# A change to a kernel

A Trainium2 kernel in raw Bass. Each change is traced through the code before it is run; then its result is given, and at the end why.

## The inputs

From the reference program:

~~~python
D_MODEL = 1024
BATCH = 1
SEQ = 512
DEPTH = 2
A_HEAD_DIM = 64
A_Q_HEADS = 8
A_KV_HEADS = 2
WINDOW = 128
ROPE_THETA = 10000.0
B_HEADS = 4
B_HEAD_DIM = 128
B_CONV = 4
B_CHUNK = 64
LRU_WIDTH = D_MODEL
LRU_BLOCKS = 4
LRU_CONV = 4
LRU_C = 8.0
D_FF = 4 * D_MODEL
A_Q_W = A_Q_HEADS * A_HEAD_DIM
A_KV_W = A_KV_HEADS * A_HEAD_DIM
B_W = B_HEADS * B_HEAD_DIM
HYB_SPLITS = (A_Q_W, A_KV_W, A_KV_W, 3 * B_W, B_W, B_HEADS, B_HEADS)
HYB_PROJ = A_Q_W + 2 * A_KV_W + 4 * B_W + 2 * B_HEADS
MIX_W = A_Q_W + B_W
N_HYB = (DEPTH + 1) // 2
N_REC = DEPTH // 2
DN_ALPHA = (2 * DEPTH) ** 0.25
DN_BETA = (8 * DEPTH) ** -0.25
LN_EPS = 1e-5
NORM_EPS = 1e-6
HEAD_DIM = 64
A_GROUPS = ((128, 1), (512, 4), (2048, 16))
A_HEADS_PER_GROUP = 4
A_HEADS = A_HEADS_PER_GROUP * len(A_GROUPS)
A_WIDTH = A_HEADS * HEAD_DIM
B_HEADS_2 = D_MODEL // HEAD_DIM
B_WIDTH = B_HEADS_2 * HEAD_DIM
N_A = DEPTH // 2
N_B = DEPTH - N_A
D_FF_2 = 2816
CONV_W = 3
ROPE_DIM = HEAD_DIM // 4
BLK = 128
def setup_inputs(seed=0):
    out = dict(first_inputs(seed))
    for name, value in second_inputs(seed + 1).items():
        if name != "x":
            out[name + "_2"] = value
    return out
def setup_inputs(seed=0):
    import zlib
    import numpy as np
    out = dict(_drawn_inputs(seed))
    spreads = {}
    factors = {'hyb_sinks': 26.336,
     'hyb_a_log': 3.104,
     'hyb_norm_w': 23.337,
     'rec_b_a': 51.386,
     'rec_b_x': 8.0,
     'conv_b_2': 4.932}
    for name, (base, spread) in spreads.items():
        noise = np.random.default_rng([zlib.crc32(name.encode()), seed]).standard_normal(out[name].shape)
        drawn = base * np.exp(spread * noise) if base else spread * noise
        out[name] = __import__('jax').numpy.asarray(drawn.astype(out[name].dtype))
    for name, factor in factors.items():
        out[name] = (out[name] * factor).astype(out[name].dtype)
    return out
~~~

## The kernel

This version passes the check below. Parts that the changes do not touch are left out, as marked.

~~~python
import numpy as np
import concourse.bass as bass
from concourse import mybir
from contextlib import ExitStack
F = mybir.dt.float32
R = mybir.dt.float32r
B16 = mybir.dt.bfloat16
ACT = mybir.ActivationFunctionType
ALU = mybir.AluOpType
AXX = mybir.AxisListType.X
T = 512
ALPHA = 4 ** 0.25
NRAW, NW = 3, 4
VEC_SIZES = [
    ("ln1g", 16), ("ln1b", 16), ("ln2g", 16), ("ln2b", 16), ("ng", 64), ("kvn", 8),
    ("hcw", 48), ("hnw", 1), ("sink", 8), ("alog", 1), ("dtb", 1),
    ("rcw", 32), ("rcb", 8), ("rba", 8), ("rbx", 8), ("lam", 8),
    ("bf", 1), ("fcw", 264), ("fcb", 88),
# ... lines 19 to 25 left out
SMALL = ["ident", "onesd", "ones", "rot1", "rot2", "causal"]
C0 = [("cos", 512), ("sin", 512), ("mi", 128), ("ms", 128), ("lv", 896), ("sel", 512), ("slide", 256)]
C2 = [("cos", 512), ("sin", 512), ("dil1", 256), ("dil3", 128), ("sel2", 256)]
def places(parts):
    at, out = 0, {}
    for name, k in parts:
        out[name] = (at, k)
# ... lines 33 to 38 stand in the diff
        out = []
        for q in range(4):
            out += [(f"w1_{l}", q * 8 + m, 8) for m in range(8)]
            out += [(f"w2_{l}", q * 8 + m, 8) for m in range(8)]
        return out
    def ffn(l):
        out = []
        for q, n in enumerate((8, 8, 6)):
            out += [(f"up_{l}", 2 * (q * 8 + i) + s, 8) for i in range(n) for s in range(2)]
            out += [(f"dn{n}_{l}", (q * 8 if n == 8 else 0) + m, n) for m in range(8)]
        return out
    plan += mlp(0)
    plan += [("rin", i, 8) for i in range(8)] + [("rwg", i, 8) for i in range(4)]
    plan += [("rin", i, 8) for i in range(8, 16)]
    plan += [("rwo", i, 8) for i in range(8)]
# ... lines 54 to 60 stand in the diff
class Signal:
    def __init__(self, sem):
        self.sem, self.n, self.value = sem, 0, {}
    def at(self, key, by=1):
        self.n += by
        self.value[key] = self.n
        return self.sem, by
class Lane:
    def __init__(self, e):
        self.e, self.met = e, {}
    def wait_ge(self, signal, key):
        if self.e is COUNT:
            return
        value = signal.value[key]
        if self.met.get(signal, 0) < value:
            self.met[signal] = value
            self.e.wait_ge(signal.sem, value)
class Count:
    def then_inc(self, sem, by):
        return self
# ... lines 81 to 86 left out
def build_program(nc, D):
    with ExitStack() as ctx:
        def sb(name, shape, dt=F):
            return ctx.enter_context(nc.sbuf_tensor(name, shape, dt))
        signals = []
        def signal(name):
            signals.append(Signal(ctx.enter_context(nc.semaphore("s_" + name))))
            return signals[-1]
# ... lines 95 to 97 left out
        X = sb("X", [128, 8, T])
        with nc.sbuf_tensor("XH", [128, 8, T], R) as XH, nc.sbuf_tensor("XL", [128, 8, T], R) as XL:
            pass
        XF = sb("XF", [128, 16, T])
        Y = sb("Y", [128, 8, T])
        TM = sb("TM", [128, 8, T])
        VEC = sb("VEC", [128, NVEC])
        CST = sb("CST", [128, len(SMALL) * 128])
        COL = sb("COL", [128, 256])
        identb = sb("IDB", [128, 128], B16)[:, :]
        causal = sb("CSL", [128, 128], B16)[:, :]
        with nc.sbuf_tensor("H", [128, 32, T], R) as H:
            pass
        AR = sb("AR", [128, 32, T])
        PS = [ctx.enter_context(nc.psum_tensor(f"ps{i}", [128, T], F)) for i in range(8)]
        cst = {n: CST[:, 128 * i:128 * i + 128] for i, n in enumerate(SMALL)}
        ident, ones, onesd = cst["ident"], cst["ones"], cst["onesd"]
        EPS5, EPS6 = COL[:, 254:255], COL[:, 255:256]
        S1, S2, RS = TM[:, 0, :], TM[:, 1, :], TM[:, 2, :]
        XHS, XLS = [XH[:, k, :] for k in range(8)], [XL[:, k, :] for k in range(8)]
        Yf = Y[:, :, :].rearrange("p a b -> p (a b)")
        ARf = AR[:, :, :].rearrange("p a b -> p (a b)")
        at0, n0 = places(C0)
        at2, n2 = places(C2)
        def vec(name, i=0, n=1, lo=0, hi=128):
            a = VEC_AT[name] + i
            return VEC[lo:hi, a:a + n]
        def c_of(base, at, name, lo=0, hi=128):
            a, k = at[name]
            return base[lo:hi, a:a + k]
        def c0(name, lo=0, hi=128):
            return c_of(Yf, at0, name, lo, hi)
        def c2(name, lo=0, hi=128):
            return c_of(ARf[:, 18 * T:], at2, name, lo, hi)
        def f32(ap):
            return ap.bitcast(F)
        def sl(i):
            return AR[:, i, :]
        def run(steps, n=None):
            while n is None or n > 0:
                if next(steps, "end") == "end":
                    break
                n = None if n is None else n - 1
        PLAN = plan_units()
        UNIT = {}
        for u, (name, at, kb) in enumerate(PLAN):
# ... lines 144 to 153 left out
        w_hi, w_lo, unit_done = signal("w_hi"), signal("w_lo"), signal("unit")
        def load_weights(sp, g):
# ... lines 156 to 162 left out
            if g >= NRAW:
                _, _, _, _, before, m = GROUPS[g - NRAW]
                sp.wait_ge(w_lo, before + m - 1)
            sp.e.dma_start(dst, src).then_inc(*raw[g % NRAW].at(g, 16))
        def split_hi(act, upto):
            for u in range(act.units, min(upto, len(PLAN))):
                (g, k), n, s = GROUP_OF[u], PLAN[u][2] * 128, u % NW
                if u == 0:
                    act.wait_ge(raw_first, 0)
                else:
                    act.wait_ge(raw[g % NRAW], g)
                if u >= NW:
                    act.wait_ge(unit_done, u - NW)
                act.e.activation(WH[:, s, 0:n], RAW[:, g % NRAW, k, 0:n], ACT.Copy).then_inc(*w_hi.at(u))
            act.units = max(act.units, min(upto, len(PLAN)))
        def split_lo(dve, upto):
            for u in range(dve.units, min(upto, len(PLAN))):
                (g, k), n, s = GROUP_OF[u], PLAN[u][2] * 128, u % NW
                dve.wait_ge(w_hi, u)
                dve.e.tensor_tensor(WL[:, s, 0:n], RAW[:, g % NRAW, k, 0:n], f32(WH[:, s, 0:n]),
                                    ALU.subtract).then_inc(*w_lo.at(u))
            dve.units = max(dve.units, min(upto, len(PLAN)))
        def split_for(split, lane, us, i, beside=0):
            if i == 0 and beside:
                split(lane, us[0] + NW)
            split(lane, us[i] + NW + (1 if i < beside else 0))
        def claim(pe, b):
            for taken, key in pe.until.pop(b, []):
                pe.wait_ge(taken, key)
# ... lines 192 to 197 left out
        def unit(pe, u, b, xh, xl, ready, fill=None):
            kb = PLAN[u][2]
            claim(pe, b)
            pe.wait_ge(w_lo, u)
            for k in range(kb):
                pe.wait_ge(*ready[k])
                mm = three(pe, PS[b][:, :], u, k, xh[k], xl[k], k == 0, k == kb - 1)
                if k == kb - 1:
                    mm.then_inc(*unit_done.at(u))
                if fill:
                    fill(k)
        def beside(pe, us, banks, xh, xl, ready):
            kb = PLAN[us[0]][2]
            for k in range(kb):
                for u, b in zip(us, banks):
                    if k == 0:
                        claim(pe, b)
                        pe.wait_ge(w_lo, u)
                    pe.wait_ge(*ready[k])
                    mm = three(pe, PS[b][:, :], u, k, xh[k], xl[k], k == 0, k == kb - 1)
                    if k == kb - 1:
                        mm.then_inc(*unit_done.at(u))
                    if (k, u) != (kb - 1, us[-1]):
                        yield
        def unit_tok(pe, us, banks, ready, strided, fill=None):
# ... lines 223 to 229 left out
            for t in range(4):
                c = w * (t % (4 // n))
                out = PS[banks[t * n // 4]][:, c:c + w]
                for k in range(8):
# ... lines 234 to 238 left out
                    mm = pe.e.matmul(out, XL[:, k, tk], wh, start=False, stop=False)
                    if n == 2 and t == 3 and k == 7:
                        mm.then_inc(*unit_done.at(us[0]))
                    mm = pe.e.matmul(out, XH[:, k, tk], wl, start=False, stop=k == 7)
                    if t == 3 and k == 7:
                        mm.then_inc(*unit_done.at(us[-1]))
                    if fill and k % 2:
                        fill(4 * t + k // 2)
        def busy(pe, n):
            for _ in range(n):
                pe.e.matmul(PS[7][:, 0:128], ident, ident, start=True, stop=True)
        def ready_of(stage, n=8):
            return [(x_lo, (stage, k)) for k in range(n)]
        x_in = [signal(f"x_in{m}") for m in range(8)]
        c_vec, c_cst, c_c0, c_c2 = signal("c_vec"), signal("c_cst"), signal("c_c0"), signal("c_c2")
        eps_set, const_b = signal("eps"), signal("const_b")
        x_hi, x_lo, x_mix, x_norm = signal("x_hi"), signal("x_lo"), signal("x_mix"), signal("x_norm")
        ev_act, ev_dve, act_own, dve_own = signal("ev_act"), signal("ev_dve"), signal("act_own"), signal("dve_own")
        st_sq, st_s2, st_s1, st_s1d, st_sum = [signal("st_" + n) for n in ("sq", "s2", "s1", "s1d", "sum")]
        st_m2, st_var, st_r = signal("st_m2"), signal("st_var"), signal("st_r")
        ln_c, ln_p, rs_sq, rs_sum = signal("ln_c"), signal("ln_p"), signal("rs_sq"), signal("rs_sum")
        gate_act, gate_dve, gate_pool = signal("gate_act"), signal("gate_dve"), signal("gate_pool")
        cv_act, cv_dve = signal("cv_act"), signal("cv_dve")
        rp_in, rp_rot, rp_sin, rp_cos, rp_out = [signal("rp_" + n) for n in ("in", "rot", "sin", "cos", "out")]
        nm_sq, nm_sum, nm_ln, nm_rs, nm_out = [signal("nm_" + n) for n in ("sq", "sum", "ln", "rs", "out")]
        at_s, at_mx, at_m, at_x, at_r, at_n = [signal("at_" + n) for n in ("s", "mx", "m", "x", "r", "n")]
        at_t, at_e, at_o, at_out = [signal("at_" + n) for n in ("t", "e", "o", "out")]
# ... lines 266 to 272 stand in the diff
            act.wait_ge(*ready)
            if m == 0:
                if n:
                    act.wait_ge(st_r, n - 1)
                act.e.activation(S2, y, ACT.Square).then_inc(*st_sq.at((n, 0)))
# ... lines 278 to 280 left out
            act.e.activation(TM[:, 6 + m % 2, :], y, ACT.Square).then_inc(*st_sq.at((n, m)))
        def stat_dve(dve, n, m, y, mean):
            if m:
# ... lines 284 to 286 left out
                dve.e.tensor_tensor(S2, S2, TM[:, 6 + m % 2, :], ALU.add).then_inc(*st_s2.at((n, m)))
            if mean and m == 7:
                dve.wait_ge(st_s1, (n, 6))
                dve.e.tensor_tensor(S1, S1, y, ALU.add).then_inc(*st_s1d.at(n))
        def stat_pool(pool, n, m, y, ready):
            if m == 7:
                return
            pool.wait_ge(*ready)
# ... lines 295 to 331 left out
        LN = [("ln1", 0, ("hwo",), "mlp0"), ("ln2", 0, ("mlp", 0, 3), "rin"),
# ... lines 333 to 344 left out
        def layer_norm_dve(dve, n):
            _, _, mix, stage = LN[n]
            stats_end_dve(dve, n)
            for i in range(10):
# ... lines 349 to 354 left out
                if 0 <= m and n < 3:
                    dve.wait_ge(x_norm, (n, m))
                    dve.e.tensor_tensor(XL[:, m, :], X[:, m, :], f32(XH[:, m, :]), ALU.subtract).then_inc(*x_lo.at((stage, m)))
        def layer_norm_pool(pool, n):
            for i in range(8):
                t = TM[:, 3 + i % 3, :]
                pool.wait_ge(ln_c, (n, i))
                pool.wait_ge(st_r, n)
                pool.e.tensor_tensor(t, t, RS, ALU.mult).then_inc(*ln_p.at((n, i)))
        def layer_norm_act(act, n):
            name, l, _, stage = LN[n]
            stats_end_act(act, n, True)
            for m in range(8):
                t = TM[:, 3 + m % 3, :]
                g, b = vec(name + "g", 8 * l + m), vec(name + "b", 8 * l + m)
                act.wait_ge(ln_p, (n, m))
                if n < 3:
                    act.wait_ge(unit_done, UNIT[READ_BEFORE[stage]][-1])
                    act.e.activation(XH[:, m, :], t, ACT.Identity, bias=b, scale=g).then_inc(*x_hi.at((stage, m)))
                act.e.activation(X[:, m, :], t, ACT.Identity, bias=b, scale=g).then_inc(*x_norm.at((n, m)))
                if n == 3:
                    act.wait_ge(x_norm, (n, m))
                    if m > 1:
                        act.wait_ge(rs_sum, ("ln", m - 2))
                    act.e.activation(TM[:, 6 + m % 2, :], X[:, m, :], ACT.Square).then_inc(*rs_sq.at(("ln", m)))
            if n == 3:
# ... lines 381 to 387 stand in the diff
                    if i > 2:
                        dve.wait_ge(x_lo, (stage, i - 3))
                    dve.wait_ge(st_r, r)
                    dve.wait_ge(*X_FROM[stage][i])
                    dve.e.scalar_tensor_tensor(TM[:, 3 + i % 3, :], X[:, i, :], vec(gname, gi + i), RS,
                                               ALU.mult, ALU.mult).then_inc(*ln_c.at((stage, i)))
                m = i - 2
                if 0 <= m:
                    dve.wait_ge(x_hi, (stage, m))
                    dve.e.tensor_tensor(XL[:, m, :], TM[:, 3 + m % 3, :], f32(XH[:, m, :]),
                                        ALU.subtract).then_inc(*x_lo.at((stage, m)))
        def rms_apply_act(act, stage):
            for m in range(8):
                act.wait_ge(unit_done, UNIT[LAST_OF_XH[stage]][-1])
                act.wait_ge(ln_c, (stage, m))
                act.e.activation(XH[:, m, :], TM[:, 3 + m % 3, :], ACT.Copy).then_inc(*x_hi.at((stage, m)))
        def rms_add_dve(dve, n, gi, on_pool, each=None):
            for i in range(10):
                if i < 8:
                    t = TM[:, 3 + i % 3, :]
                    dve.wait_ge(st_r, n)
                    if i > 2:
                        dve.wait_ge(*X_ADDED[n][i - 3])
                    dve.e.scalar_tensor_tensor(t, Y[:, i, :], vec("ng", gi + i), RS, ALU.mult, ALU.mult).then_inc(*ln_c.at((n, "y", i)))
                    if i not in on_pool:
                        dve.wait_ge(ln_c, (n, "y", i))
                        dve.e.tensor_tensor(X[:, i, :], X[:, i, :], t, ALU.add).then_inc(*x_mix.at((("add", n), i)))
                if each and i > 1:
                    each(i - 2)
        def rms_add_pool(pool, n, on_pool):
            for i in on_pool:
                pool.wait_ge(ln_c, (n, "y", i))
# ... lines 420 to 426 stand in the diff
                pe.wait_ge(rs_sq, (n, m))
                pe.e.matmul(PS[6][:, :], onesd, TM[:, 6 + m % 2, :], start=m == 0, stop=m == 7).then_inc(*rs_sum.at((n, m)))
            busy(pe, 12)
            pe.until[6] = [(st_r, (n, "x"))]
        def rms_squares_act(act, n, m):
            act.wait_ge(*X_ADDED[n][m])
            if m > 1:
                act.wait_ge(rs_sum, (n, m - 2))
            act.e.activation(TM[:, 6 + m % 2, :], X[:, m, :], ACT.Square).then_inc(*rs_sq.at((n, m)))
        def rms_end_act(act, n):
            act.wait_ge(rs_sum, (n, 7))
            act.wait_ge(ln_c, (n, "y", 7))
            rstd_act(act, RS, PS[6][:, :], 1.0, EPS6, ("rstd", n, "x")).then_inc(*st_r.at((n, "x")))
        def rms_add_on_pe(pe, n, stage):
            steps = beside(pe, UNIT[stage][:3], (0, 1, 2), XHS, XLS, ready_of(stage))
            claim(pe, 6)
            for m in range(8):
                run(steps, 3 if m < 7 else None)
                pe.wait_ge(rs_sq, (n, m))
                pe.e.matmul(PS[6][:, :], onesd, TM[:, 6 + m % 2, :], start=m == 0, stop=m == 7).then_inc(*rs_sum.at((n, m)))
            pe.until[6] = [(st_r, (n, "x"))]
        def rms_add_on_dve(dve, n, gi, gj, stage):
            def low(m):
                dve.wait_ge(x_hi, (stage, m))
# ... lines 451 to 503 left out
        def softplus_act(act, own, out, x, tmp, ready):
            u, w, l, d = tmp
            act.wait_ge(*ready)
            act.e.activation(u, x, ACT.Abs).then_inc(*gate_act.at((own, "abs")))
            yield
            act.wait_ge(gate_act, (own, "abs"))
            act.e.activation(u, u, ACT.Exp, scale=-1.0).then_inc(*gate_act.at((own, "exp")))
            yield
            yield
            act.wait_ge(gate_dve, (own, "w"))
            act.e.activation(l, w, ACT.Ln).then_inc(*gate_act.at((own, "ln")))
            yield
            for _ in range(6):
                yield
        def softplus_dve(dve, own, out, x, tmp):
# ... lines 519 to 555 left out
        def rope_act(act, key, u, b, dst, scale, view=lambda bank: bank):
# ... lines 557 to 567 left out
        class Attention:
            def __init__(self, tag, jobs, sbanks, tbanks, lse=False):
                self.tag, self.jobs, self.sbanks, self.tbanks, self.lse = tag, jobs, sbanks, tbanks, lse
            def scores(self, i):
                return PS[self.sbanks[i % len(self.sbanks)]][:, 0:self.jobs[i]["nk"]]
            def turned(self, i):
                return PS[self.tbanks[i % len(self.tbanks)]]
        def acol(i, k):
            return COL[:, 8 * (i % 3) + k:8 * (i % 3) + k + 1]
        def attention_pe(pe, a, out_free):
            tag, jobs, ns, nt = a.tag, a.jobs, len(a.sbanks), len(a.tbanks)
            n = len(jobs)
            def scores(i):
                j = jobs[i]
                nk, w = j["nk"], j["mask"].shape[1]
# ... lines 583 to 590 left out
            for i in range(n + 3):
                t = i - 2
                if 0 <= t < n:
# ... lines 594 to 599 left out
                    for x in range(nb):
                        mm = pe.e.transpose(a.turned(t)[:, 128 * x:128 * x + 128], TM[:, t % 3, 128 * x:128 * x + 128], ident)
# ... lines 602 to 645 left out
        def attention_act(act, a, then):
            tag, jobs, n = a.tag, a.jobs, len(a.jobs)
            for i in range(n + 3):
                t = i - 2
                if 0 <= t < n:
                    nk = jobs[t]["nk"]
                    if t > 1:
                        act.wait_ge(at_o, (tag, t - 2))
                    act.wait_ge(at_t, (tag, t))
                    act.e.activation(TM[:, 3 + t % 2, 0:nk], a.turned(t)[:, 0:nk], ACT.Copy).then_inc(*at_e.at((tag, t)))
                if i < n:
                    j = jobs[i]
                    if i > 2:
                        act.wait_ge(at_t, (tag, i - 3))
                    act.wait_ge(at_m, (tag, i))
                    exp = act.e.activation(TM[:, i % 3, 0:j["nk"]], a.scores(i), ACT.Exp, bias=acol(i, 0), accum_out=acol(i, 1))
                    if "sink" in j:
                        exp = act.e.activation(acol(i, 2), j["sink"], ACT.Exp, bias=acol(i, 0))
                    exp.then_inc(*at_x.at((tag, i)))
                if 0 <= i - 3 < n:
                    then(i - 3)
                yield
        def mix_out_pe(pe, name, n, nk, banks, ahead=None):
# ... lines 669 to 901 left out
        AHEAD_BANKS = {"hwo": (4, 5, 6), "woa": (4, 5, 6), "wob": (3, 4, 5)}
        QKV, Z, QA = [sl(i) for i in range(12)], [sl(12 + i) for i in range(4)], [sl(16 + i) for i in range(4)]
        KA, VA, GR, BR = sl(20), sl(21), sl(22), sl(23)
# ... lines 905 to 1230 left out
            dve.e.tensor_tensor(c_, P, e_, ALU.mult).then_inc(*did.at("at"))
# ... lines 1232 to 1253 left out
                dve.e.tensor_tensor(f_, f_, P, ALU.subtract).then_inc(*did.at(("T", lv)))
# ... lines 1255 to 1267 left out
                    dve.e.tensor_copy(sn, P[:, 128:256]).then_inc(*did.at(("S", c)))
# ... lines 1269 to 1271 left out
                    dve.e.scalar_tensor_tensor(sn, so, gl[:, c:c + 1], P[:, 128:256], ALU.mult, ALU.add).then_inc(*did.at(("S", c)))
# ... lines 1273 to 1325 left out
            def out_free(i):
                j = window_jobs[i]["j"]
                if j:
                    pe.wait_ge(x_lo, ("hwo", j - 1))
                else:
                    claim(pe, 7)
# ... lines 1332 to 1343 left out
            def then(i):
                j = window_jobs[i]["j"]
                if i % 8 == 7:
                    act.wait_ge(at_o, ("win", i))
                    act.e.activation(XH[:, j, :], PS[7][:, :], ACT.Copy).then_inc(*x_hi.at(("hwo", j)))
# ... lines 1349 to 1351 left out
            def then(i):
                j = window_jobs[i]["j"]
                if i % 8 == 7:
                    dve.wait_ge(x_hi, ("hwo", j))
                    dve.e.tensor_tensor(XL[:, j, :], PS[7][:, :], f32(XH[:, j, :]), ALU.subtract).then_inc(*x_lo.at(("hwo", j)))
# ... lines 1357 to 1526 left out
        DQ, DK, DV = [sl(i) for i in range(6)], [sl(6 + i) for i in range(6)], [sl(12 + i) for i in range(6)]
        LC, NM = COL[:, 32:80], COL[:, 80:128]
# ... lines 1529 to 1540 left out
        QKV_UNITS = qkv_units()
# ... lines 1542 to 1549 left out
        DIL = [(0, (0, 1)), (0, (2, 3)), (1, (0, 1)), (1, (2, 3))] + [(jb, (0, 1, 2, 3)) for jb in range(2, 6)]
# ... lines 1551 to 1571 left out
        def dil_col(base, d, hp, n, count=1):
# ... lines 1573 to 1700 left out
        def v_pair_act(act, dst, us, banks):
            act.wait_ge(unit_done, us[1])
            if us[0] % NW > us[1] % NW:
                dst = dst[::-1]
            for i, b in enumerate(banks):
                src = PS[b][:, :].rearrange("p (t n c) -> p t n c", t=2, n=2)
                for n in range(2):
                    v = act.e.activation(dst[n][:, 256 * i:256 * i + 256].rearrange("p (t c) -> p t c", t=2), src[:, :, n, :], ACT.Copy)
            v.then_inc(*ev_act.at(us[1]))
        def dil_exp_act(act, d):
            blocks, _ = dil_blocks(d)
            for hp in range(2):
# ... lines 1713 to 1715 left out
                for n, cols, *_ in blocks:
                    e = act.e.activation(dil_p(d, hp)[:, cols], PS[4 + hp][:, cols], ACT.Exp,
                                         bias=dil_col(NM, d, hp, n), accum_out=dil_col(LC, d, hp, n))
# ... lines 1719 to 1760 left out
        def dil_max_dve(dve, d):
            jb, ns = DIL[d]
            blocks, width = dil_blocks(d)
            for hp in range(2):
# ... lines 1765 to 1768 left out
                else:
                    dve.e.reduce_max(dil_col(NM, d, hp, ns[0], len(ns)), PS[4 + hp][:, :].rearrange("p (a b) -> p a b", a=len(ns)),
                                     AXX, negate=True).then_inc(*dl_m.at((d, hp)))
        def dilated_in_dve(dve):
            us0 = UNIT["qkv"]
            def rope(i):
                _, _, what, jb = QKV_UNITS[i]
# ... lines 1776 to 1845 left out
        def dilated_mix_pe(pe):
            pe.until[4], pe.until[5], pe.until[6] = [[(dl_r, ("sum", g))] for g in range(3)]
            ahead = beside(pe, UNIT["woa"][:3], AHEAD_BANKS["woa"], XHS[:6], XLS[:6], ready_of("woa", 6))
            for jb in range(6):
# ... lines 1850 to 1857 left out
                for d in [d for d in range(8) if DIL[d][0] == jb]:
                    for n, cols, q, k, k0 in dil_blocks(d)[0]:
                        nb = (cols.stop - cols.start) // 128
                        for x in range(nb):
                            for hp in range(2):
                                lo = 64 * hp
                                pe.wait_ge(dl_e, (d, hp))
                                c = k0 + x
                                mm = pe.e.matmul(PS[b][lo:lo + 64, q], DV[jb][:, 128 * c + lo:128 * c + lo + 64],
# ... lines 1867 to 1877 left out
        def dilated_mix_act(act):
            def take(jb):
                act.wait_ge(dl_o, jb)
                act.e.activation(apart(DQ[jb], jb), beside4(PS[jb % 2][:, :], jb), ACT.Copy).then_inc(*dl_v.at(jb))
            take(0)
            for jb in range(6):
# ... lines 1884 to 1888 left out
                act.e.activation(XH[:, jb, :], DQ[jb], ACT.Copy).then_inc(*x_hi.at(("woa", jb)))
                if jb == 2:
                    split_hi(act, UNIT["woa"][0] + NW)
        def dilated_mix_dve(dve):
            for jb in range(6):
                dve.wait_ge(dl_w, jb)
                dve.wait_ge(dl_v, jb)
                dve.e.tensor_tensor(DQ[jb], DQ[jb], PS[2 + jb % 2][:, :], ALU.mult).then_inc(*dl_y.at(jb))
                dve.wait_ge(x_hi, ("woa", jb))
# ... lines 1898 to 2051 stand in the diff
            mix_out_pe(pe, "hwo", 0, 8, AHEAD_BANKS["hwo"], hybrid_mix_pe(pe))
            layer_norm_pe(pe, 0)
            mlp_pe(pe, 0)
            layer_norm_pe(pe, 1)
            recurrent_pe(pe)
# ... lines 2057 to 2061 left out
            mix_y_pe(pe, "woa", 4, 6, dilated_mix_pe(pe))
            stats_end_pe(pe, 4, False)
            rms_add_on_pe(pe, 4, "up_0")
# ... lines 2065 to 2073 left out
        def scalar_engine(act):
# ... lines 2075 to 2086 left out
            rms_apply_act(act, "qkv")
            dilated_in_act(act)
            dilated_mix_act(act)
            mix_y_act(act, "woa", 4, 6)
            stats_end_act(act, 4, False)
            rms_add_on_act(act, 4, 16, "up_0")
            ffn_act(act, 0, 5)
            stats_end_act(act, 5, False)
# ... lines 2095 to 2101 stand in the diff
            stats_end_act(act, 6, False)
            rms_add_on_act(act, 6, 48, "up_1")
            ffn_act(act, 1, 7)
            stats_end_act(act, 7, False)
        def vector_engine(dve):
# ... lines 2107 to 2109 left out
            mix_out_dve(dve, "hwo", 0, AHEAD_BANKS["hwo"], lambda m: (x_in[m], 0))
# ... lines 2111 to 2117 left out
            layer_norm_dve(dve, 3)
            rms_apply_dve(dve, "qkv", "ng", 0, "ln")
            dilated_in_dve(dve)
            dilated_mix_dve(dve)
            mix_y_dve(dve, "woa", 4)
# ... lines 2123 to 2129 stand in the diff
            rms_add_on_dve(dve, 6, 40, 48, "up_1")
            ffn_dve(dve, 1, 7)
            rms_add_dve(dve, 7, 56, ON_POOL[7])
        def gpsimd_engine(pool):
            start_pool(pool)
# ... lines 2135 to 2170 left out
        def _(eng):
            sync_engine(lane(eng))
        @block.tensor
        def _(eng):
            tensor_engine(lane(eng))
        @block.scalar
        def _(eng):
            scalar_engine(lane(eng))
        @block.vector
        def _(eng):
            vector_engine(lane(eng))
        @block.gpsimd
        def _(eng):
# ... lines 2184 to 2238 left out
def kernel(**inputs):
# ... lines 2240 to 2243 left out
    I = {k: _np.asarray(v) for k, v in inputs.items()}
# ... lines 2245 to 2256 left out
    qa, ka, va, qkv, z, be, al = _np.split(w, [512, 640, 768, 2304, 2816, 2820], axis=1)
# ... lines 2258 to 2291 left out
    def at(v, lo):
        out = _np.zeros((128, 1), f)
        out[lo:lo + v.shape[0], 0] = v
        return out
    V = dict(
# ... lines 2297 to 2315 left out
~~~

## The check

Each version is built for the chip and then run in the instruction-level simulator with its race detector on. The run must end, and the outputs must be finite and agree with the reference within bounds. A version can fail by a data race, a semaphore race, a deadlock, NaN or inf, wrong values, a read of memory that it has not written, or a refusal by the build. The simulator fills memory that was never written with NaN and refuses most reads of bytes that still belong to an earlier tile.

## Change 1, to the kernel above

~~~diff
--- before.py
+++ after.py
@@ -33,6 +33,7 @@
         at += k
     return out, at
 QKV_ORDER = [0, 1, 12, 13, 2, 9, 14, 15, 10, 11, 16, 17, 3, 4, 5, 6, 7, 8]
+KVF_ORDER = [0, 1, 2, 3, 4, 11, 12, 5, 6, 13, 14, 7, 8, 15, 16, 9, 10]
 def plan_units():
     plan = [("hyb", i, 8) for i in range(23)] + [("hwo", i, 8) for i in range(8)]
     def mlp(l):
@@ -54,7 +55,7 @@
     plan += mlp(1)
     plan += [("qkv", i, 8) for i in QKV_ORDER] + [("woa", i, 6) for i in range(8)]
     plan += ffn(0)
-    plan += [("kvf", i, 8) for i in range(17)] + [("wqb", i, 8) for i in range(8)]
+    plan += [("wqb", i, 8) for i in range(8)] + [("kvf", i, 8) for i in KVF_ORDER]
     plan += [("wob", i, 8) for i in range(8)]
     plan += ffn(1)
     return plan
@@ -266,7 +267,7 @@
         d_pe, d_act = [signal(f"d_pe{h}") for h in range(4)], [signal(f"d_act{h}") for h in range(4)]
         d_dve, d_pool = [signal(f"d_dve{h}") for h in range(4)], [signal(f"d_pool{h}") for h in range(4)]
         pe_own, pool_own = signal("pe_own"), signal("pool_own")
-        fox_in, out_done = signal("fox_in"), signal("out_done")
+        fox_in, out_done = [signal(f"fox_in{i}") for i in range(3)], signal("out_done")
         def tables(act):
             act.e.preload_act_table_set("natural_log_exp_and_others")
         def stat_act(act, n, m, y, ready):
@@ -381,7 +382,7 @@
                 act.wait_ge(rs_sum, ("ln", 7))
                 rstd_act(act, RS, PS[6][:, :], 1.0, EPS6, ("rstd", "ln")).then_inc(*st_r.at("ln"))
         X_FROM = {"qkv": [(x_norm, (3, m)) for m in range(8)]}
-        LAST_OF_XH = {"qkv": "w1_1", "up_0": "woa", "kvf": "up_0", "wqb": "kvf", "up_1": "wob"}
+        LAST_OF_XH = {"qkv": "w1_1", "up_0": "woa", "wqb": "up_0", "kvf": "wqb", "up_1": "wob"}
         def rms_apply_dve(dve, stage, gname, gi, r):
             for i in range(10):
                 if i < 8:
@@ -420,7 +421,7 @@
                 pool.e.tensor_tensor(X[:, i, :], X[:, i, :], TM[:, 3 + i % 3, :], ALU.add).then_inc(*ln_p.at((n, "add", i)))
         ON_POOL = {4: (2, 4, 6), 5: (1, 3, 5), 6: (2, 4, 6), 7: (1, 3, 5)}
         X_ADDED = {n: [(ln_p, (n, "add", i)) if i in ON_POOL[n] else (x_mix, (("add", n), i)) for i in range(8)] for n in ON_POOL}
-        X_FROM["kvf"] = X_FROM["wqb"] = X_ADDED[5]
+        X_FROM["wqb"] = X_ADDED[5]
         def rms_sums_pe(pe, n):
             claim(pe, 6)
             for m in range(8):
@@ -1898,154 +1899,272 @@
                 dve.e.tensor_tensor(XL[:, jb, :], DQ[jb], f32(XH[:, jb, :]), ALU.subtract).then_inc(*x_lo.at(("woa", jb)))
                 if jb == 2:
                     split_lo(dve, UNIT["woa"][0] + NW)
-        QZ, KC, FV = [sl(i) for i in range(16)], [sl(16 + i) for i in range(16)], [Y[:, i, :] for i in range(8)]
-        CR, ONE, NC = TM[0:16, 6, :], TM[0:16, 7, :], TM[0:16, 0, :]
+        FQ, FK, FV = [sl(i) for i in range(8)], [sl(8 + i) for i in range(8)], [Y[:, i, :] for i in range(8)]
+        GAINED = [sl(16 + i) for i in range(8)]
+        CUM = ARf[:, 26 * T:30 * T].bitcast(B16).rearrange("p (j t) -> p j t", j=8)
+        PIECE = ARf[0:16, 30 * T:30 * T + 768].bitcast(B16).rearrange("p (i t) -> p i t", i=3)
+        ONEB = ARf[:, 30 * T + 768:30 * T + 832].bitcast(B16)
+        CR, ONE = TM[0:16, 6, :], TM[0:16, 7, :]
         FROW = [TM[0:16, 3, :], TM[0:16, 4, :], TM[0:16, 5, :], TM[0:16, 0, :], TM[0:16, 1, :]]
+        fx_s, fx_m, fx_x, fx_r, fx_n = [signal("fx_" + n) for n in ("s", "m", "x", "r", "n")]
+        fx_t, fx_e, fx_o, fx_v = [signal("fx_" + n) for n in ("t", "e", "o", "v")]
         def kvf_units():
             us, out, i = UNIT["kvf"], [], 0
-            for what in ["f", 0, 1, "v0", "v2", "v4", "v6"] + list(range(2, 8)):
-                n = 2 if str(what)[0] == "v" else 1
-                out.append((us[i:i + n], [(i + x) % 4 for x in range(n)], what))
+            for what, jb in [("f", 0)] + [(c, 2 * g + x) for g in range(4) for c, x in (("k", 0), ("k", 1), ("vv", 0))]:
+                n = 2 if what == "vv" else 1
+                out.append((us[i:i + n], [(i + x) % 4 for x in range(n)], what, jb))
                 i += n
             return out
+        KVF_UNITS = kvf_units()
+        def places_of(i):
+            return 0 if i < 3 else 16 if KVF_UNITS[i][2] == "vv" else 8
+        FOX = [(jb, n) for jb in range(8) for n in range(4)]
+        FOX_AT = [at + 3 * n for at in (10, 23, 36, 49, 62, 76, 90, 102) for n in range(4)]
+        def fox_p(s, hp):
+            return TM[:, (2 * s + hp) % 6, :]
+        def fox_pt(s, hp, x=None):
+            jb, n = FOX[s]
+            at = (16 + 5 * (jb % 2)) * T + 1280 * hp + 64 * n * (n + 1)
+            return ARf[:, at:at + 128 * (n + 1)] if x is None else ARf[:, at + 128 * x:at + 128 * x + 128]
+        def fox_scores_pe(pe, s):
+            jb, n = FOX[s]
+            nk = 128 * (n + 1)
+            for hp in range(2):
+                lo = 64 * hp
+                if s:
+                    pe.wait_ge(fx_x, (s - 1, hp))
+                else:
+                    claim(pe, 4 + hp)
+                pe.e.matmul(PS[4 + hp][:, 0:nk], ONEB[lo:lo + 3, :], CUM[lo:lo + 3, jb, 0:nk], start=True, stop=False)
+            for hp in range(2):
+                pe.e.matmul(PS[4 + hp][:, nk - 128:nk], identb, causal, start=False, stop=False)
+            pe.wait_ge(ev_act, UNIT["kvf"][KVF_AT["k", jb]])
+            for hp in range(2):
+                lo = 64 * hp
+                pe.e.matmul(PS[4 + hp][:, 0:nk], FQ[jb][lo:lo + 64, 128 * n:128 * n + 128], FK[jb][lo:lo + 64, 0:nk],
+                            start=False, stop=True).then_inc(*fx_s.at((s, hp)))
+        KVF_AT = {(what, jb): us[0] - UNIT["kvf"][0] for us, _, what, jb in KVF_UNITS}
+        def fox_turn_pe(pe, s, hp):
+            _, n = FOX[s]
+            if (s, hp) == (0, 0):
+                claim(pe, 7)
+            else:
+                pe.wait_ge(fx_e, (s, 0) if hp else (s - 1, 1))
+            pe.wait_ge(fx_n, (s, hp))
+            for x in range(n + 1):
+                mm = pe.e.transpose(PS[7][:, 128 * x:128 * x + 128], fox_p(s, hp)[:, 128 * x:128 * x + 128], ident)
+            mm.then_inc(*fx_t.at((s, hp)))
+        def fox_out_pe(pe, jb, ns):
+            if ns[0] == 0:
+                if jb:
+                    pe.wait_ge(fx_v, jb - 1)
+                else:
+                    claim(pe, 6)
+            pe.wait_ge(ev_act, UNIT["kvf"][KVF_AT["vv", jb - jb % 2] + 1])
+            for n in ns:
+                s = 4 * jb + n
+                for x in range(n + 1):
+                    for hp in range(2):
+                        lo = 64 * hp
+                        pe.wait_ge(fx_e, (s, hp))
+                        mm = pe.e.matmul(PS[6][lo:lo + 64, 128 * n:128 * n + 128], FV[jb][:, 128 * x + lo:128 * x + lo + 64],
+                                         fox_pt(s, hp, x), start=x == 0, stop=x == n)
+            if ns[-1] == 3:
+                mm.then_inc(*fx_o.at(jb))
+        def fox_steps_pe(pe):
+            pe.wait_ge(pool_own, "ones")
+            for i in range(3):
+                pe.wait_ge(fox_in[i], 1)
+            place = 0
+            for s, (jb, n) in enumerate(FOX):
+                while place < FOX_AT[s]:
+                    yield
+                    place += 1
+                if s > 1:
+                    fox_turn_pe(pe, s - 2, 0)
+                fox_scores_pe(pe, s)
+                yield
+                place += 1
+                if s > 1:
+                    fox_turn_pe(pe, s - 2, 1)
+                if 0 < jb < 7 and n > 1:
+                    fox_out_pe(pe, jb - 1, (0, 1, 2) if n == 2 else (3,))
+            while place < 112:
+                yield
+                place += 1
+            for s in (30, 31):
+                for hp in range(2):
+                    fox_turn_pe(pe, s, hp)
         def fox_in_pe(pe):
-            ready = ready_of("kvf")
-            run(beside(pe, UNIT["kvf"][:3], (0, 1, 2), XHS, XLS, ready))
-            for us, banks, what in kvf_units():
-                if len(us) == 2:
-                    unit_tok(pe, us, banks, ready, False)
-                elif us[0] >= UNIT["kvf"][3]:
-                    unit(pe, us[0], banks[0], XHS, XLS, ready)
-                for b in banks:
-                    pe.until[b] = [(ev_act, us[-1])]
             wqb, ready = UNIT["wqb"], ready_of("wqb")
             run(beside(pe, wqb[:3], (0, 1, 2), XHS, XLS, ready))
             for i, u in enumerate(wqb):
                 if i >= 3:
                     unit(pe, u, i % 4, XHS, XLS, ready)
-                pe.until[i % 4] = [(ev_act, u), (ev_dve, u)]
+                pe.until[i % 4] = [(ev_act, u)]
+            ready, steps = ready_of("kvf"), fox_steps_pe(pe)
+            for i, (us, banks, what, jb) in enumerate(KVF_UNITS):
+                fill = (lambda k: run(steps, 1)) if i > 2 else None
+                if what == "vv":
+                    unit_tok(pe, us, banks, ready, False, fill)
+                else:
+                    unit(pe, us[0], banks[0], XHS, XLS, ready, fill)
+                for b in banks:
+                    pe.until[b] = [(ev_act, us[-1])]
+            run(steps)
+        def fox_exp_act(act, s):
+            _, n = FOX[s]
+            nk = 128 * (n + 1)
+            for hp in range(2):
+                act.wait_ge(fx_m, (s, hp))
+                if s > 2:
+                    act.wait_ge(fx_t, (s - 3, hp))
+                act.e.activation(fox_p(s, hp)[:, 0:nk], PS[4 + hp][:, 0:nk], ACT.Exp, bias=fox_col(s, hp, 0),
+                                 accum_out=fox_col(s, hp, 1)).then_inc(*fx_x.at((s, hp)))
+        def fox_col(s, hp, k):
+            at = 32 + 8 * (s % 3) + 4 * hp + k
+            return COL[:, at:at + 1]
+        def fox_keep_act(act, s, hp):
+            _, n = FOX[s]
+            act.wait_ge(fx_t, (s, hp))
+            act.e.activation(fox_pt(s, hp), PS[7][:, 0:128 * (n + 1)], ACT.Copy).then_inc(*fx_e.at((s, hp)))
+        def fox_take_act(act, jb):
+            act.wait_ge(fx_o, jb)
+            act.e.activation(FQ[jb], PS[6][:, :], ACT.Copy).then_inc(*fx_v.at(jb))
+        def fox_steps_act(act):
+            place = 0
+            for s, (jb, n) in enumerate(FOX):
+                while place < FOX_AT[s]:
+                    yield
+                    place += 1
+                if 1 < jb and n == 0:
+                    fox_take_act(act, jb - 2)
+                if s > 1:
+                    fox_keep_act(act, s - 2, 0)
+                fox_exp_act(act, s)
+                yield
+                place += 1
+                if s > 1:
+                    fox_keep_act(act, s - 2, 1)
+            while place < 112:
+                yield
+                place += 1
+            for s in (30, 31):
+                for hp in range(2):
+                    fox_keep_act(act, s, hp)
         def fox_in_act(act):
-            gates = softplus_act(act, "f", FROW[0], FROW[0], FROW[1:5], (gate_dve, "-f"))
-            for us, banks, what in kvf_units():
-                u = us[0]
-                if what == "f":
-                    split_for(split_hi, act, UNIT["kvf"], 0, 3)
-                    act.wait_ge(unit_done, u)
-                    act.e.activation(FROW[0], PS[banks[0]][0:16, :], ACT.Identity, bias=vec("bf", 0, 1, 0, 16)).then_inc(*ev_act.at(u))
-                elif len(us) == 2:
-                    v = int(what[1])
-                    if v == 0:
-                        run(gates, 2)
-                    split_hi(act, u + NW)
-                    v_pair_act(act, FV[v:v + 2], us, banks)
-                    split_hi(act, us[1] + NW)
-                    if v < 4:
-                        run(gates, 4)
-                    if v == 4:
-                        run(gates)
-                else:
-                    split_for(split_hi, act, UNIT["kvf"], u - UNIT["kvf"][0], 3)
-                    act.wait_ge(unit_done, u)
-                    act.e.activation(KC[2 * what], PS[banks[0]][:, :], ACT.Copy).then_inc(*ev_act.at(u))
             rms_apply_act(act, "wqb")
             for i, u in enumerate(UNIT["wqb"]):
                 split_for(split_hi, act, UNIT["wqb"], i, 3)
-                if i == 0:
-                    act.wait_ge(pool_own, "zero q")
                 act.wait_ge(unit_done, u)
-                act.e.activation(QZ[2 * i][0:64, :], PS[i % 4][0:64, :], ACT.Copy, scale=0.125).then_inc(*ev_act.at(u))
+                act.e.activation(FQ[i], PS[i % 4][:, :], ACT.Copy, scale=0.125).then_inc(*ev_act.at(u))
+            for m in range(8):
+                act.wait_ge(ln_c, ("kvf", m))
+                act.e.activation(XH[:, m, :], GAINED[m], ACT.Copy).then_inc(*x_hi.at(("kvf", m)))
+            gates = softplus_act(act, "f", FROW[0], FROW[0], FROW[1:5], (gate_dve, "-f"))
+            steps = fox_steps_act(act)
+            for i, (us, banks, what, jb) in enumerate(KVF_UNITS):
+                split_hi(act, us[0] + NW)
+                run(steps, places_of(i))
+                if what == "f":
+                    act.wait_ge(unit_done, us[0])
+                    act.e.activation(FROW[0], PS[banks[0]][0:16, :], ACT.Identity, bias=vec("bf", 0, 1, 0, 16)).then_inc(*ev_act.at(us[0]))
+                    run(gates)
+                elif what == "k":
+                    act.wait_ge(unit_done, us[0])
+                    act.e.activation(FK[jb], PS[banks[0]][:, :], ACT.Copy).then_inc(*ev_act.at(us[0]))
+                else:
+                    v_pair_act(act, FV[jb:jb + 2], us, banks)
+                    split_hi(act, us[1] + NW)
+            run(steps)
+        def fox_max_dve(dve, s):
+            _, n = FOX[s]
+            for hp in range(2):
+                dve.wait_ge(fx_s, (s, hp))
+                dve.e.reduce_max(fox_col(s, hp, 0), PS[4 + hp][:, 0:128 * (n + 1)], AXX, negate=True).then_inc(*fx_m.at((s, hp)))
+        def fox_norm_dve(dve, s):
+            _, n = FOX[s]
+            for hp in range(2):
+                p = fox_p(s, hp)[:, 0:128 * (n + 1)]
+                dve.wait_ge(fx_x, (s, hp))
+                dve.e.reciprocal(fox_col(s, hp, 2), fox_col(s, hp, 1)).then_inc(*fx_r.at((s, hp)))
+                dve.wait_ge(fx_r, (s, hp))
+                dve.e.tensor_scalar(p, p, fox_col(s, hp, 2), None, ALU.mult).then_inc(*fx_n.at((s, hp)))
+        def fox_steps_dve(dve):
+            place = 0
+            for s in range(32):
+                while place < FOX_AT[s]:
+                    yield
+                    place += 1
+                if s:
+                    fox_norm_dve(dve, s - 1)
+                fox_max_dve(dve, s)
+            while place < 112:
+                yield
+                place += 1
+            fox_norm_dve(dve, 31)
+        def gate_pieces_dve(dve):
+            dve.e.memset(ONE, 1.0).then_inc(*gate_dve.at("one"))
+            dve.wait_ge(gate_dve, ("f", "out"))
+            dve.wait_ge(gate_dve, "one")
+            dve.e.tensor_tensor_scan(CR, ONE, FROW[0], 0.0, ALU.mult, ALU.add).then_inc(*gate_dve.at("c"))
+            dve.wait_ge(gate_dve, "c")
+            for i in range(3):
+                dve.e.tensor_copy(PIECE[:, i, :], CR).then_inc(*gate_dve.at(("piece", i)))
+                dve.wait_ge(gate_dve, ("piece", i))
+                if i < 2:
+                    dve.e.tensor_tensor(CR, CR, PIECE[:, i, :], ALU.subtract).then_inc(*gate_dve.at(("rest", i)))
+                    dve.wait_ge(gate_dve, ("rest", i))
         def fox_in_dve(dve):
-            gates = softplus_dve(dve, "f", FROW[0], FROW[0], FROW[1:5])
-            for us, banks, what in kvf_units():
-                u = us[0]
-                if what == "f":
-                    split_for(split_lo, dve, UNIT["kvf"], 0, 3)
-                    dve.wait_ge(ev_act, u)
-                    dve.e.tensor_scalar(FROW[0], FROW[0], -1.0, None, ALU.mult).then_inc(*gate_dve.at("-f"))
-                elif len(us) == 2:
-                    v = int(what[1])
-                    if v == 0:
-                        run(gates, 2)
-                    split_lo(dve, us[1] + NW)
-                    if v < 4:
-                        run(gates, 4)
-                    if v == 4:
-                        run(gates)
-                        dve.e.memset(ONE, 1.0).then_inc(*gate_dve.at("one"))
-                        dve.wait_ge(gate_dve, ("f", "out"))
-                        dve.wait_ge(gate_dve, "one")
-                        dve.e.tensor_tensor_scan(CR, ONE, FROW[0], 0.0, ALU.mult, ALU.add).then_inc(*gate_dve.at("c"))
-                        dve.wait_ge(gate_dve, "c")
-                        dve.e.tensor_scalar(NC, CR, -1.0, None, ALU.mult).then_inc(*gate_dve.at("-c"))
-                else:
-                    split_for(split_lo, dve, UNIT["kvf"], u - UNIT["kvf"][0], 3)
             rms_apply_dve(dve, "wqb", "ng", 32, (5, "x"))
             for i, u in enumerate(UNIT["wqb"]):
                 split_for(split_lo, dve, UNIT["wqb"], i, 3)
-                if i == 0:
-                    dve.wait_ge(pool_own, "zero q")
-                dve.wait_ge(unit_done, u)
-                dve.e.tensor_scalar(QZ[2 * i + 1][64:128, :], PS[i % 4][64:128, :], 0.125, None, ALU.mult).then_inc(*ev_dve.at(u))
+                dve.e.scalar_tensor_tensor(GAINED[i], X[:, i, :], vec("kvn", i), RS, ALU.mult, ALU.mult).then_inc(*ln_c.at(("kvf", i)))
+            for m in range(8):
+                dve.wait_ge(x_hi, ("kvf", m))
+                dve.e.tensor_tensor(XL[:, m, :], GAINED[m], f32(XH[:, m, :]), ALU.subtract).then_inc(*x_lo.at(("kvf", m)))
+            gates = softplus_dve(dve, "f", FROW[0], FROW[0], FROW[1:5])
+            steps = fox_steps_dve(dve)
+            for i, (us, banks, what, jb) in enumerate(KVF_UNITS):
+                split_lo(dve, us[0] + NW)
+                run(steps, places_of(i))
+                if what == "f":
+                    dve.wait_ge(ev_act, us[0])
+                    dve.e.tensor_scalar(FROW[0], FROW[0], -1.0, None, ALU.mult).then_inc(*gate_dve.at("-f"))
+                    run(gates)
+                    gate_pieces_dve(dve)
+                elif what == "vv":
+                    split_lo(dve, us[1] + NW)
+            run(steps)
         def fox_in_pool(pool):
             pool.wait_ge(unit_done, UNIT["dn6_0"][-1])
-            pool.e.memset(AR[:, 0:16, :], 0.0).then_inc(*pool_own.at("zero q"))
-            for i in range(8):
-                pool.wait_ge(ev_act, UNIT["kvf"][1 + i if i < 2 else 9 + i])
-                pool.e.tensor_copy(KC[2 * i + 1], KC[2 * i]).then_inc(*pool_own.at(("k", i)))
-            pool.wait_ge(gate_dve, "-c")
-            pool.wait_ge(pool_own, ("k", 7))
-            for par, lo in ((0, 64), (1, 0)):
-                hs = slice(par, 16, 2)
-                pool.e.dma_start(AR[lo:lo + 1, 16 + par:32:2, :], CR[hs, :]).then_inc(*fox_in.at(("k", par), 16))
-                pool.e.dma_start(AR[lo + 1:lo + 2, 16 + par:32:2, :], ONE[hs, :]).then_inc(*fox_in.at(("k1", par), 16))
-                pool.e.dma_start(AR[lo:lo + 1, par:16:2, :], ONE[hs, :]).then_inc(*fox_in.at(("q1", par), 16))
-                pool.e.dma_start(AR[lo + 1:lo + 2, par:16:2, :], NC[hs, :]).then_inc(*fox_in.at(("q", par), 16))
-        fox_jobs = []
-        for jb in range(8):
-            for hp in range(2):
-                h, lo = 2 * jb + hp, 64 * hp
-                for n in range(4):
-                    nk = 128 * (n + 1)
-                    fox_jobs.append(dict(
-                        q=QZ[h][:, 128 * n:128 * n + 128], k=KC[h][:, 0:nk], nk=nk, mask=causal,
-                        v=[FV[jb][:, 128 * c + lo:128 * c + lo + 64] for c in range(n + 1)],
-                        out=PS[jb % 3][lo:lo + 64, 128 * n:128 * n + 128], jb=jb))
-        foxes = Attention("fox", fox_jobs, (3, 4, 5), (6, 7))
+            pool.e.memset(ONEB, 1.0).then_inc(*pool_own.at("ones"))
+            for i in range(3):
+                pool.wait_ge(gate_dve, ("piece", i))
+                for par in range(2):
+                    at = 64 * par + i
+                    pool.e.dma_start(CUM[at:at + 1, :, :], PIECE[par:16:2, i, :]).then_inc(*fox_in[i].at(par, 16))
         def fox_mix_pe(pe):
-            def out_free(i):
-                jb = fox_jobs[i]["jb"]
-                if jb > 2:
-                    pe.wait_ge(x_lo, ("wob", jb - 3))
-                else:
-                    claim(pe, jb)
-            pe.wait_ge(fox_in, ("q", 1))
-            pe.wait_ge(ev_dve, UNIT["wqb"][7])
-            pe.wait_ge(ev_act, UNIT["wqb"][7])
-            run(attention_pe(pe, foxes, out_free))
+            for b in (4, 5):
+                pe.until[b] = [(fx_x, (31, b - 4))]
+            pe.until[7] = [(fx_e, (31, 1))]
+            for jb in (6, 7):
+                fox_out_pe(pe, jb, (0, 1, 2, 3))
+            pe.until[6] = [(fx_v, 7)]
             ahead = beside(pe, UNIT["wob"][:3], AHEAD_BANKS["wob"], XHS, XLS, ready_of("wob"))
-            for b in AHEAD_BANKS["wob"]:
-                pe.until[b] = [(at_x, ("fox", 63))]
-            for b in (6, 7):
-                pe.until[b] = [(at_e, ("fox", 63))]
             run(ahead, 21)
-            for jb in (5, 6, 7):
-                pe.until[jb % 3] = [(x_lo, ("wob", jb))]
             return ahead
         def fox_mix_act(act):
-            def then(i):
-                jb = fox_jobs[i]["jb"]
-                if i % 8 == 7:
-                    act.wait_ge(at_o, ("fox", i))
-                    act.e.activation(XH[:, jb, :], PS[jb % 3][:, :], ACT.Copy).then_inc(*x_hi.at(("wob", jb)))
-            run(attention_act(act, foxes, then))
+            act.wait_ge(unit_done, UNIT["kvf"][-1])
+            for jb in range(8):
+                if jb in (0, 1):
+                    fox_take_act(act, 6 + jb)
+                act.e.activation(XH[:, jb, :], FQ[jb], ACT.Copy).then_inc(*x_hi.at(("wob", jb)))
             split_hi(act, UNIT["wob"][0] + NW)
         def fox_mix_dve(dve):
-            def then(i):
-                jb = fox_jobs[i]["jb"]
-                if i % 8 == 7:
-                    dve.wait_ge(x_hi, ("wob", jb))
-                    dve.e.tensor_tensor(XL[:, jb, :], PS[jb % 3][:, :], f32(XH[:, jb, :]), ALU.subtract).then_inc(*x_lo.at(("wob", jb)))
-            run(attention_dve(dve, foxes, then))
+            for jb in range(8):
+                dve.wait_ge(x_hi, ("wob", jb))
+                dve.e.tensor_tensor(XL[:, jb, :], FQ[jb], f32(XH[:, jb, :]), ALU.subtract).then_inc(*x_lo.at(("wob", jb)))
             split_lo(dve, UNIT["wob"][0] + NW)
         def tensor_engine(pe):
             hybrid_in_pe(pe)
@@ -2095,7 +2214,6 @@
             for m in range(8):
                 rms_squares_act(act, 5, m)
             rms_end_act(act, 5)
-            rms_apply_act(act, "kvf")
             fox_in_act(act)
             fox_mix_act(act)
             mix_y_act(act, "wob", 6, 8)
@@ -2123,7 +2241,6 @@
             rms_add_on_dve(dve, 4, 8, 16, "up_0")
             ffn_dve(dve, 0, 5)
             rms_add_dve(dve, 5, 24, ON_POOL[5])
-            rms_apply_dve(dve, "kvf", "kvn", 0, (5, "x"))
             fox_in_dve(dve)
             fox_mix_dve(dve)
             mix_y_dve(dve, "wob", 6)
~~~

### Trace

1. Hunks in order.
- `KVF_ORDER` is added, and `plan_units` puts `wqb` before `kvf`.
- `fox_in` becomes three semaphores.
- `LAST_OF_XH` and `X_FROM` follow the new stage order.
- The fox section is rewritten. AR slots: FQ 0-7, FK 8-15, GAINED 16-23, turned probabilities 16T-26T, CUM 26T-30T, then PIECE and ONEB. PSUM banks: scores 4/5, output 6, transposes 7. Probabilities use TM 0-5. New semaphores are `fx_*`.
- Both engine programs drop `rms_apply_*("kvf")`.

2. Does the weight order match its use? Formerly f was 0, k0,k1 were 1,2, v was 3-10 and k2-k7 were 11-16. `KVF_ORDER` gives 0 | 1,2 | 3,4 | 11,12 | 5,6 | 13,14 | 7,8 | 15,16 | 9,10, which is exactly f, k, k, vv per pair. Unit counts: 31+64+28+64+18+8+68 = 281, so wqb is 281-288 and kvf starts at 289. The v pairs start at 292, 296, 300 and 304, all slot 0 mod 4, so no pair wraps. The group loading lines are left out.

3. Sizes. CUM is 4T fp32 = 4096 bf16 = 8x512. PIECE is 768 fp32 = 1536 bf16 = 3x512. ONEB ends at 30T+832 = 16192, below 16384. `fox_pt`: 1280 per hp, 2560 = 5T per parity, so 16T-21T and 21T-26T. Nothing overlaps except GAINED, taken next.

4. Is GAINED overwritten early? DVE writes it after `rms_apply_dve` waited for `st_r` and every X add. Act's XH copy waits `ln_c ("kvf", m)`, and DVE's XL waits `x_hi`. The first `fox_pt` write needs `fx_t`, issued by PE after it waited `x_lo ("kvf", 7)`. XH itself is rewritten only after act waited `unit_done` for all eight wqb units. Ordered.

5. Forget-gate pieces. Each `tensor_copy` into PIECE and each subtraction is followed by a self-wait. Pool waits `("piece", i)` and sends two DMAs of 16 on `fox_in[i]`; PE waits key 1, value 32, the full sum of both. No partial count can meet it. Row 64*par+i, column j receives head 2j+par, matching `CUM[lo:lo+3, jb]`. Dropping the -c term of the query is a constant per softmax row, so the result is unchanged. Three bf16 pieces carry the fp32 value.

6. Legality. Both bf16 matmuls take SBUF operands and K=3 at partitions 0 or 64; q and k both start at `lo`. Only the first writer of bank 4+hp has `start=True`, and the rest accumulate over subsets of its columns. `fox_out_pe` puts the two hp halves in different quadrants, so their starts do not clear each other. Pool touches SBUF only.

7. Do the three lanes agree on places? Fills are 16 per vv and 8 per k after item 2: 4*16+6*8 = 112. First trip, place 10, s=0: PE scores, DVE max, act exp. Middle, s=16 at place 62 lies inside k5 (56-63); k4 was copied by act after its places 48-55, so `ev_act` for k4 is reachable. Last, s=31 at 111; the remaining turns run in `run(steps)`.

8. Deadlock question. PE `fox_turn_pe(s-2, 0)` needs `fx_n (s-2)`, which DVE gives at step s-1, and `fx_e (s-3, 1)`, which act gives in the second half of step s-1. Act's exp(s) needs `fx_t (s-3)`, given at PE step s-1. `fox_take_act(jb-2)` at n=0 needs `fx_o(jb-2)`, given at step (jb-1, 3). The first PE fill waits for pieces that need only unit f, already finished. Act's `split_hi(us[0]+NW)` waits at most for unit us[0]-1. No cycle.

9. Buffer reuse. TM slot (2s+hp)%6 returns after three steps, guarded by `fx_t (s-3, hp)`. The score banks wait `fx_x (s-1, hp)`, which follows `fx_m`. Bank 7 waits `fx_e`. `fox_pt` of block jb is first written after `fox_take_act(jb-2)`. COL columns have period 3 and the same waits cover them. FROW in TM 0,1,3-5 is finished before `fox_in`. These close.

10. Final block: who orders the reads of FQ? `fox_take_act` writes `FQ[jb]` and increments `fx_v`; then act runs `act.e.activation(XH[:, jb, :], FQ[jb], ACT.Copy)`. For jb 0-5, PE waited `fx_v(jb)` before the next output, and act later waited that output's `fx_o`. For 6, `fx_o(7)` follows PE's wait on `fx_v(6)`. For 7, take(7) is issued at jb=1, and act then issues copies 1 to 7 with no wait at all. PE's `pe.until[6] = [(fx_v, 7)]` does not return to act.

11. Is that harmless? Act is a strict FIFO in issue, but the Trainium skill's VectorE page says a same-engine read-after-write is not made safe by the drain, and that the compiler treats it as needing a semaphore. It also reports that one intervening DVE op removed the stale read. Six copies stand between here, so stale values are unlikely. But no semaphore orders the write of FQ[7] with act's read. The surrounding code self-waits on such pairs, for example `act.wait_ge(gate_act, (own, "abs"))` and `act.wait_ge(x_norm, (n, m))`.

12. Ends of banks: wob claims 3, 4 and 5, with `ev_act` and `fx_x (31, ...)`. Bank 6 waits `fx_v` 7 and bank 7 waits `fx_e (31, 1)`. These close too.

13. Weighing: arithmetic, indices and progress agree throughout. The one access left without an observed completion is act's read of FQ[7] after its own `fox_take_act(7)`. If the detector demands a semaphore for a same-engine read-after-write at any distance, a data race is met there first. If it accepts the distance, the version would pass. The forecast leans narrowly to the race.

Verdict before the run: it fails with a data race (chance of passing: 45 in 100).

### Result

The version failed with a data race.

~~~text
RaceCondition: Single-core race (core 0)
READ(AR) without proper synchronization with prior op WRITE(AR) which is Activation instruction #1305, but this READ is only synchronized with Activation instructions through #1303.
Prior Instruction I-15674 : ACT Activation wait:S[s_fx_o]>=8 out=[dt.float32@AR_set+3584:[[16384, 128], [1, 512]]] in=[dt.float32@ps6_set:[[512, 128], [1, 512]], 0, 1, 0] func=ActivationFunctionType.Copy  update:S[s_fx_v]++1
Current Instruction I-15681 : ACT Activation out=[dt.float32r@XH_set+3584:[[4096, 128], [1, 512]]] in=[dt.float32@AR_set+3584:[[16384, 128], [1, 512]], 0, 1, 0] func=ActivationFunctionType.Copy  update:S[s_x_hi]++1
~~~

## Trying a fix

Step 10 found this. Write I-15674, Activation #1305, is `fox_take_act(7)` at `AR_set+3584`, which is `FQ[7]`; read I-15681 is its copy to `XH`. ACT is known complete only through #1303. A wait on `fx_v` in front of the copy supplies the missing completion.

~~~diff
--- before.py
+++ after.py
@@ -2160,4 +2160,5 @@
                 if jb in (0, 1):
                     fox_take_act(act, 6 + jb)
+                act.wait_ge(fx_v, jb)
                 act.e.activation(XH[:, jb, :], FQ[jb], ACT.Copy).then_inc(*x_hi.at(("wob", jb)))
             split_hi(act, UNIT["wob"][0] + NW)
~~~

Each copy now waits for the take that wrote its `FQ[jb]`. Every such take stands earlier in the ACT stream, so the added wait cannot close a cycle; for `jb` 7 it waits for count 8, which `fox_take_act(7)` supplies. DVE reads `FQ[jb]` after `x_hi`, so it inherits the order. What remains is a later race or wrong values that the first error hid, though the printed waits close, which weighs towards a pass. Chance of passing: 87 in 100.

The patched version passed the check.

The run confirms that the wait on `fx_v` closes the reported race and that none is left behind it in this check; the patched version was not run on a chip. It cures the fault. The wait that decides is the one at `jb` 7, where ACT stalls until its own take has completed. The waits for `jb` 0 to 6 repeat an order that the code already gave. No part of the change is given up.

## Why change 1 failed

The rule comes from the message: a read is accepted only when the engine has observed completion of the earlier write, even one of its own. Before the change ACT and DVE read each output from PSUM after `at_o`, so no engine read its own SBUF copy back. Harm on a chip is not settled: the Trainium skill's VectorE page reports stale reads for adjacent instructions, and here six copies stand between.

The trace in hindsight. The trace's forecast was right. Step 10 decided it by naming the pair, `FQ[7]` written by take(7) and read by copy 7, and step 11's count of six copies holds, as copies 1 to 6. Step 6 is false in "Both bf16 matmuls take SBUF operands and K=3": the `ONEB` by `CUM` product has K=3, while `identb` by `causal` spans 128 partitions. The result settles step 13's doubt: distance on the same engine does not satisfy the detector. Step 2 left the weight grouping to left-out lines. The patched version shows no second fault, and it differs by the added wait alone.

To carry over. When a change makes an engine read back what that engine itself wrote, find for every index, the last one above all, the semaphore wait or explicit drain by which that engine observes its own write; a wait held by another engine counts only if it leads back.
